# A change to a kernel

A Trainium2 kernel in raw Bass. Each change is traced through the code before it is run; then its result is given, and at the end why.

## The inputs

From the reference program:

~~~python
D_MODEL = 1024
BATCH = 1
SEQ = 256
DEPTH = 1
DEC_BATCH = 8
DEC_SEQ = 1
PAST_LEN = 1024
PAGE_SIZE = 128
CONV_WIDTH = D_MODEL // 4
CONV_K = 3
ATTN_HEAD_DIM = 64
ATTN_HEADS = (D_MODEL - CONV_WIDTH) // ATTN_HEAD_DIM
ATTN_WIDTH = ATTN_HEADS * ATTN_HEAD_DIM
D_MIX = CONV_WIDTH + ATTN_WIDTH
D_IN_PROJ = 3 * CONV_WIDTH + 3 * ATTN_WIDTH
DILATED_PATTERNS = ((128, 1), (512, 4), (2048, 16))
WINDOW_MAX = max(w for w, _ in DILATED_PATTERNS)
ATTN_SCALE = 1.0 / math.sqrt(ATTN_HEAD_DIM)
N_BUCKETS = 32
MAX_DISTANCE = WINDOW_MAX
MEM_TOKENS = 256
MEM_HEADS = 4
MEM_HEAD_DIM = D_MODEL // MEM_HEADS
MEM_WIDTH = MEM_HEADS * MEM_HEAD_DIM
MEM_SCALE = 1.0 / math.sqrt(MEM_HEAD_DIM)
N_EXPERTS = 32
TOP_K = 4
D_FF = D_MODEL
SWIGLU_LIMIT = 7.0
SWIGLU_ALPHA = 1.702
EXPERT_BLOCK = 128
LN_EPS = 1e-5
DEEPNORM_ALPHA = (2 * DEPTH) ** 0.25
DEEPNORM_BETA = (8 * DEPTH) ** -0.25
NEG_INF = -1e30
kernel_name = 'hymba_conv_dilated_attn_moe_decoder_step'
~~~

The reference program's inputs, by name, type and shape:

~~~text
x_prompt: float32 [1, 256, 1024]
x_sample: float32 [8, 1, 1024]
mem_prompt: float32 [1, 256, 1024]
cache_win_k: float32 [1, 8, 1024, 12, 64]
cache_win_v: float32 [1, 8, 1024, 12, 64]
state_conv: float32 [1, 8, 2, 256]
cache_mem_k: float32 [1, 8, 256, 4, 256]
cache_mem_v: float32 [1, 8, 256, 4, 256]
rel_bias_table: float32 [32, 12]
w_in: float32 [1, 1024, 3072]
w_conv: float32 [1, 3, 256]
w_out: float32 [1, 1024, 1024]
ln1_g: float32 [1, 1024]
ln1_b: float32 [1, 1024]
w_mem_q: float32 [1, 1024, 1024]
w_mem_k: float32 [1, 1024, 1024]
w_mem_v: float32 [1, 1024, 1024]
w_mem_o: float32 [1, 1024, 1024]
ln2_g: float32 [1, 1024]
ln2_b: float32 [1, 1024]
w_router: float32 [1, 1024, 32]
b_router: float32 [1, 32]
w_gate_up: float32 [1, 32, 1024, 2048]
b_gate_up: float32 [1, 32, 2048]
w_down: float32 [1, 32, 1024, 1024]
b_down: float32 [1, 32, 1024]
ln3_g: float32 [1, 1024]
ln3_b: float32 [1, 1024]
~~~

## The kernel

This version passes the check below. Parts that the changes do not touch are left out, as marked.

~~~python
import math
from contextlib import ExitStack
import numpy as np
import concourse.bass as bass
from concourse import mybir
F32 = mybir.dt.float32
BF16 = mybir.dt.bfloat16
I32 = mybir.dt.int32
ALU = mybir.AluOpType
ACT = mybir.ActivationFunctionType
AX = mybir.AxisListType
P = 128
D = 1024
DC = D // P
NP_ = 256
NS = 8
T = NP_ + NS
TCH = [(0, P), (P, P), (2 * P, NS)]
CW = 256
H = 12
E = 64
AW = H * E
HP = H // 2
NPROJ = 3 * CW + 3 * AW
MH = 4
MT = 256
NX = 32
TOPK = 4
SLOTS = 64
EPS = 1e-5
ALPHA = 2 ** 0.25
PAST = 1024
PATTERNS = ((128, 1), (512, 4), (2048, 16))
NEG = -1e30
RING = 12
ROWB = (4, 6, 0)
BY_DVE = 5
BY_ACT = (5, 6)
GB0, GC0, HH0, Q0, K0, V0 = 0, 2, 4, 6, 12, 18
def reach(d):
    return sum(1 for w, s in PATTERNS if 0 <= d <= w and d % s == 0)
def bucket(d):
    half = 16
    if d < half:
        return d
    f = np.log(np.float32(d) / np.float32(half)) / np.float32(math.log(2048 / half)) * np.float32(half)
    return min(half + int(f), 31)
def sample_positions():
    pos = [p for p in range(PAST) if reach(PAST - p)]
    return pos
def constants():
# ... lines 52 to 54 left out
    parts["iota"] = np.tile(np.arange(1, SLOTS + 1), (P, 2))
# ... lines 56 to 59 left out
    def column(d):
        c = np.zeros(P)
        c[bucket(max(d, 0))] = 1
        c[32] = math.log(reach(d)) if reach(d) else NEG
        return c
# ... lines 65 to 67 left out
    parts["limit"] = np.tile(np.arange(1, 5) * SLOTS, (P, 1))
# ... lines 69 to 73 left out
CONST, CONST_AT = constants()
NCONST = CONST.shape[1]
def stream():
    s = [("xp", 0), ("mp", 0)] + [("win", i) for i in range(12)]
    for i in range(4):
        s += [("qb", i), ("wk", 2 * i), ("wk", 2 * i + 1), ("wmv", i)]
    s += [("wmk", i) for i in range(4)] + [("wv", b) for b in range(NS)]
    s += [("wout", i) for i in range(4)] + [("wmq", i) for i in range(4)]
    for i in range(4):
        s += [("mqb", i), ("mk", 2 * i), ("mk", 2 * i + 1)]
    s += [("mv", b) for b in range(NS)] + [("wmo", i) for i in range(4)]
    return s
STREAM = stream()
AT = {key: n for n, key in enumerate(STREAM)}
NPRE = len(STREAM)
FILL = {1: 0, 2: 1, 4: 2, 5: 3, 7: 4, 8: 5, 10: 6, 11: 7}
PER_EXPERT = 12
def decoder_layer(nc, x_prompt, x_sample, mem_prompt, cache_win_k, cache_win_v, state_conv, cache_mem_k,
                  cache_mem_v, rel_bias_table, w_in, w_conv, w_out, ln1_g, ln1_b, w_mem_q, w_mem_k, w_mem_v,
                  w_mem_o, ln2_g, ln2_b, w_router, b_router, w_gate_up, b_gate_up, w_down, b_down, ln3_g,
                  ln3_b, const, y_prompt, y_sample, o_wk, o_wv, o_conv, o_mk, o_mv, o_sk, o_sv, o_sconv):
    ctx = ExitStack()
    with ctx:
        def sem(name):
            return ctx.enter_context(nc.semaphore(name))
        ring = ctx.enter_context(nc.sbuf_tensor("ring", [P, RING, 2048], F32))
        ARENA = 28600
        arena = ctx.enter_context(nc.sbuf_tensor("arena", [P, ARENA], F32))
        nswi = ctx.enter_context(nc.sbuf_tensor("nswi", [1, 1], I32))
        ps = ctx.enter_context(nc.psum_tensor("ps", [P, 8, 512], F32))
        psf = ps[:, :, :].rearrange("p b n -> p (b n)")
        scratch_bias = nc.dram_tensor("scratch_bias", [H, P, 384], F32, kind="Internal").ap()
        scratch_q = nc.dram_tensor("scratch_q", [NS, AW], F32, kind="Internal").ap()
        scratch_mq = nc.dram_tensor("scratch_mq", [NS, D], F32, kind="Internal").ap()
        scratch_self = nc.dram_tensor("scratch_self", [NS, H], F32, kind="Internal").ap()
        top = [0]
        def region(n):
            a = top[0]
            top[0] += n
            assert top[0] <= ARENA, top[0]
            return a
        def view(a, *dims):
            n = int(np.prod(dims))
            v = arena[:, a:a + n]
            if len(dims) == 2:
                return v.rearrange("p (a b) -> p a b", a=dims[0])
            if len(dims) == 3:
                return v.rearrange("p (a b c) -> p a b c", a=dims[0], b=dims[1])
            return v
        a_const = region(NCONST)
        cst = view(a_const, NCONST)
        def con(name):
            a, n = CONST_AT[name]
            return cst[:, a:a + n]
# ... lines 128 to 131 left out
        def tiny(n):
            a = cut[0]
            cut[0] += n
            assert cut[0] <= 700
            return small[:, a:a + n]
# ... lines 137 to 193 left out
        xTe = view(m0, DC, P)
# ... lines 195 to 212 left out
        cmax, over, lim4 = view(m2 + 798 + T, 1), view(m2 + 799 + T, 1), view(m2 + 800 + T, 4)
        g3 = view(m2 + 804 + T, 2, D)
        assert m2 + 804 + T + 2 * D <= a_bias + D
        extra = [view(a, 2048) for a in (a_memT, a_memv, a_lg, a_bias + D)]
        yo = view(a_memT, 3, D)
        landed = [sem(f"landed{s}") for s in range(RING)]
        landed_extra = [sem(f"landed_extra{i}") for i in range(4)]
# ... lines 220 to 289 left out
        s_nsw = sem("s_nsw")
# ... lines 291 to 315 left out
        def loads(n):
            return {"wk": 3, "wv": 3, "qb": 0, "mqb": 0}.get(STREAM[n][0], 1)
        def landed_at(n):
            return 16 * sum(loads(m) for m in range(n % RING, n + 1, RING))
        LBASE = [16 * sum(loads(m) for m in range(s, NPRE, RING)) for s in range(RING)]
        def arrived(eng, key):
            n = AT[key]
            if key[0] in ("qb", "mqb"):
                if key[0] == "qb":
                    eng.wait_ge(s_spread, 16 * (key[1] + 1))
                else:
                    eng.wait_ge(s_mq[key[1]], 16)
                return
            eng.wait_ge(landed[n % RING], landed_at(n))
        def slot(key):
            return ring[:, AT[key] % RING, :]
        def quarters(key):
            return slot(key).rearrange("p (k n) -> p k n", k=4)
        def halves(key):
            return slot(key).rearrange("p (k n) -> p k n", k=2)
        DENSE = ["win"] * 6 + ["wmv"] * 2 + ["wmk"] * 2 + ["wout"] * 2 + ["wmq"] * 2 + ["wmo"] * 2
        GROUP0 = {w: DENSE.index(w) for w in ("win", "wmv", "wmk", "wout", "wmq", "wmo")}
        TILE0 = {"win": 0, "wmv": 24, "wmk": 28, "wout": 32, "wmq": 40, "wmo": 48}
        def reader_done(eng, n):
            what, i = STREAM[n]
            if what == "xp":
                eng.wait_ge(s_xT, DC)
            elif what == "mp":
                eng.wait_ge(s_mT, DC)
            elif what in GROUP0:
                if i % 2 == 0:
                    eng.wait_ge(s_half, GROUP0[what] + i // 2 + 1)
                else:
                    per = 2 if what in ("wmv", "wmk") else 4
                    eng.wait_ge(s_dn, TILE0[what] + per * (i // 2 + 1))
            elif what == "qb":
                eng.wait_ge(s_kq, 2 * i + 2)
            elif what == "wk":
                eng.wait_ge(s_kr, i + 1)
            elif what == "mqb":
                if 2 * i < BY_DVE:
                    eng.wait_ge(s_kr2, min(2 * i + 2, BY_DVE))
                if 2 * i + 1 >= BY_DVE:
                    eng.wait_ge(s_kq, NS + 2 * i + 2 - BY_DVE)
            elif what == "mk":
                if i in BY_ACT:
                    eng.wait_ge(s_ka, BY_ACT.index(i) + 1)
                else:
                    eng.wait_ge(s_kr2, min(i, BY_DVE) + 1)
            else:
                eng.wait_ge(s_sav, i // 4 + 1 + (2 if what == "mv" else 0))
        def expert_slot(a, i):
            if i < 4 and a == 0:
                return extra[i]
            return ring[:, (NPRE + (i - 4 if i >= 4 else 8 + i)) % RING, :]
        def expert_landed(a, i):
            if i < 4 and a == 0:
                return landed_extra[i]
            return landed[(NPRE + (i - 4 if i >= 4 else 8 + i)) % RING]
        def item_arrived(eng, it, a, i):
            s = (NPRE + (i - 4 if i >= 4 else 8 + i)) % RING
            if i >= 4:
                eng.wait_ge(landed[s], 32 * it + (16 * a + 16 + LBASE[s]))
            elif a == 1:
                eng.wait_ge(landed[s], 16 * it + (16 + LBASE[s]))
            else:
                eng.wait_ge(landed_extra[i], 16 * it + 16)
        gate_rows = w_gate_up[0]
        down_rows = w_down[0]
        pos = sample_positions()
        assert pos == list(range(0, 512, 16)) + list(range(512, 896, 4)) + list(range(896, PAST))
        block = ctx.enter_context(nc.Block())
        @block.sync
        def _(sp):
            sp.dma_start(ring[:, 0, :].rearrange("p (k n) -> p k n", k=2),
                         x_prompt[0].rearrange("(k p) n -> p k n", p=P)).then_inc(landed[0], 16)
            sp.dma_start(cst, const).then_inc(s_const, 16)
            sp.dma_start(xh[0:NS, 2, :], x_sample.rearrange("b s d -> (b s) d")).then_inc(s_const, 16)
            sp.dma_start(tab[0:NX, :], rel_bias_table).then_inc(s_const, 16)
            sp.dma_start(xh[0:2 * NS, 0, 0:CW], state_conv[0].rearrange("b k c -> (b k) c")).then_inc(s_const, 16)
            for n, (what, i) in enumerate(STREAM):
# ... lines 397 to 402 left out
                if what == "mp":
                    sp.dma_start(two, mem_prompt[0].rearrange("(k p) n -> p k n", p=P)).then_inc(done, 16)
                elif what in GROUP0:
                    w = {"win": w_in, "wmk": w_mem_k, "wmv": w_mem_v, "wout": w_out, "wmq": w_mem_q,
                         "wmo": w_mem_o}[what][0]
                    r0, c0 = 512 * (i % 2), 512 * (i // 2)
                    sp.dma_start(ring[:, n % RING, :].rearrange("p (k n) -> p k n", k=4),
                                 w[r0:r0 + 512, c0:c0 + 512].rearrange("(k p) n -> p k n", p=P)).then_inc(done, 16)
                elif what in ("wk", "wv"):
                    c = (cache_win_k if what == "wk" else cache_win_v)[0, i].rearrange("s h e -> s (h e)")
                    sp.dma_start(two[0:32, 0, 0:AW],
                                 c[0:512].rearrange("(s r) n -> s r n", r=16)[:, 0, :]).then_inc(done, 16)
                    sp.dma_start(two[32:P, 0, 0:AW],
                                 c[512:896].rearrange("(s r) n -> s r n", r=4)[:, 0, :]).then_inc(done, 16)
                    sp.dma_start(two[:, 1, 0:AW], c[896:PAST]).then_inc(done, 16)
                else:
                    c = (cache_mem_k if what == "mk" else cache_mem_v)[0, i].rearrange("m h e -> m (h e)")
                    sp.dma_start(two, c.rearrange("(k p) n -> p k n", p=P)).then_inc(done, 16)
            def expert_load(e, a, i):
                dst, done = expert_slot(a, i), expert_landed(a, i)
                if i < 8:
                    src = gate_rows[bass.ds(e, 1), i * P:(i + 1) * P, :].rearrange("a p n -> (a p) n")
                    sp.dma_start(dst, src).then_inc(done, 16)
                else:
                    src = down_rows[bass.ds(e, 1), (i - 8) * 2 * P:(i - 7) * 2 * P, :].rearrange(
                        "a (k p) n -> p (a k) n", p=P)
                    sp.dma_start(dst.rearrange("p (k n) -> p k n", k=2), src).then_inc(done, 16)
            def item_read(k, i):
                if i < 7:
                    sp.wait_ge(e_wu, 7 * k + (i + 1))
                elif i == 7:
                    sp.wait_ge(e_gu, k + 1)
                elif i < 11:
                    sp.wait_ge(e_du, 3 * k + (i - 7))
                else:
                    sp.wait_ge(e_dn, k + 1)
            def pair_loads(e, it):
                for a in range(2):
                    for i in range(PER_EXPERT):
                        item_read(2 * it + a if i < 4 else 2 * it + (a + 1), i)
                        expert_load(e + a, a, i)
            sp.wait_ge(s_sc, H + MH)
            expert_load(0, 0, 0)
            sp.wait_ge(s_av, H + MH)
            sp.wait_ge(s_mst, 32)
            expert_load(0, 0, 1)
            expert_load(0, 0, 2)
            sp.wait_ge(s_sat, 4)
            expert_load(0, 0, 3)
            for i in range(PER_EXPERT):
                reader_done(sp, NPRE + i - RING)
                expert_load(i // 8, i // 8, (i + 4) % PER_EXPERT)
            for i in range(4, PER_EXPERT):
                item_read(0, i)
                expert_load(1, 1, i)
            with sp.Fori(1, NX // 2) as it:
                pair_loads(it * 2, it - 1)
            sp.wait_ge(s_nsw, 1)
            pairs = sp.value_load(nswi[0:1, 0:1], min_val=16, max_val=80)
            with sp.If(pairs > NX // 2):
                with sp.Fori(NX // 2, pairs) as it:
                    pair_loads((it % 16) * 2, it - 1)
            yp = y_prompt[0].rearrange("(k p) n -> p k n", p=P)
            for t in range(3):
                sp.wait_ge(s_yo, t + 1)
                if t < 2:
                    sp.dma_start(yp[:, t, :], yo[:, t, :]).then_inc(s_yst, 16)
                else:
# ... lines 471 to 476 left out
        def _(pool):
            nc.gpsimd.memset(tab[NX:NX + 1, :], 1.0).then_inc(s_zero, 1)
            pool.wait_ge(s_zero, 1)
            nc.gpsimd.memset(bgu, 0.0).then_inc(s_zero, 1)
            pool.wait_ge(s_const, 64)
            pool.wait_ge(s_zero, 2)
            nc.gpsimd.tensor_copy(tab8[0:NX + 1, :].rearrange("p (b h) -> p b h", b=NS),
                                  tab[0:NX + 1, :].unsqueeze(1).broadcast_to((NX + 1, NS, H))).then_inc(s_zero, 1)
            pool.dma_start(bgu[0:NX, :], b_gate_up[0]).then_inc(s_par, 16)
            with nc.allow_non_contiguous_dma(reason="columns of small parameters"):
                for k in range(3):
                    pool.dma_start(wc[:, k, :], w_conv[0, k].rearrange("(c p) -> p c", p=P)).then_inc(s_par, 16)
                for g, b, gc, bc in ((ln1_g, ln1_b, gcol[0], bcol[0]), (ln2_g, ln2_b, gcol[1], bcol[1])):
                    pool.dma_start(gc, g[0].rearrange("(c p) -> p c", p=P)).then_inc(s_par, 16)
                    pool.dma_start(bc, b[0].rearrange("(c p) -> p c", p=P)).then_inc(s_par, 16)
                pool.dma_start(brc[0:NX, :], b_router[0].rearrange("(e a) -> e a", a=1)).then_inc(s_par, 16)
            pool.dma_start(o_sconv[0, :, 0, :], state_conv[0, :, 1, :]).then_inc(s_stored, 16)
            pool.wait_ge(s_bt_out, 1)
            pool.dma_start(scratch_bias, lg[0:H, 0, 0:384].unsqueeze(1).broadcast_to((H, P, 384))).then_inc(s_bscr, 16)
            pool.wait_ge(s_bscr, 16)
            pool.dma_start(bias, bass.AP(scratch_bias.tensor, P - 1, [[383, P], [P * 384, H], [1, 256]])).then_inc(
                s_bias, 16)
            def spread(kind, src, width, i, done):
                n = AT[(kind, i)]
                reader_done(pool, n - RING)
                dst = ring[:, n % RING, 0:2 * width].rearrange("p (b n) -> p b n", b=2)
                pool.dma_start(dst, src[2 * i:2 * i + 2].unsqueeze(0).broadcast_to((P, 2, width))).then_inc(
                    done, 16)
            def products(kq, kk, width, b):
                arrived(pool, (kq, b // 2))
                arrived(pool, (kk, b))
                q = slot((kq, b // 2))[:, (b % 2) * width:(b % 2 + 1) * width]
                k = halves((kk, b))[:, :, 0:width]
                nc.gpsimd.tensor_tensor(k, k, q.unsqueeze(1).broadcast_to((P, 2, width)), ALU.mult).then_inc(
                    s_kq, 1)
# ... lines 512 to 556 left out
        def _(act):
# ... lines 558 to 560 left out
            def dense_out(n, dst, width, scale=1.0):
                act.wait_ge(s_dn, n + 1)
                nc.scalar.activation(dst, ps[:, n % 4, 0:width], ACT.Copy, scale=scale).then_inc(s_dn_out, 1)
            for n in range(24):
                dense_out(n, proj[:, n, :], T, 0.125 if Q0 <= n < K0 else 1.0)
            def expo(h, wide_):
                act.wait_ge(s_nm, h + 1)
                b = h % 2
                parts = ((0, 256), (256, 512)) if wide_ else ((0, 128), (128, 384))
                for c, (a, z) in enumerate(parts):
                    src = ps[:, 4 + b, a:z] if wide_ else lg[:, b, a:z]
                    nc.scalar.activation(lg[:, b, a:z], src, ACT.Exp, bias=nm[:, b, c:c + 1],
                                         accum_out=sm[:, b, c:c + 1]).then_inc(s_ex, 1)
            def pt_out(h, n):
                act.wait_ge(s_pt, h + 1)
                if h >= 2:
                    act.wait_ge(s_av, h - 1)
                nc.scalar.copy(pt[:, h % 2, 0:n], ps[:, 6, 0:n]).then_inc(s_pt_out, 1)
            def av_out(h):
                act.wait_ge(s_av, h + 1)
                r = E * (h % 2)
                nc.scalar.copy(mixT[r:r + E, 2 + h // 2, 0:NP_], ps[r:r + E, 7, 0:NP_]).then_inc(s_av_out, 1)
# ... lines 583 to 596 left out
            def sample_exp(k, n, own_score):
                act.wait_ge(s_snm, k + 1)
                nc.scalar.activation(es[0:n, 0:256], ps[0:n, 4, 0:256], ACT.Exp, bias=ssm[0:n, 2:3],
                                     accum_out=ssm[0:n, 3:4]).then_inc(s_sex, 1)
                if own_score:
                    nc.scalar.activation(es[0:n, 256:257], ssm[0:n, 0:1], ACT.Exp,
                                         bias=ssm[0:n, 2:3]).then_inc(s_sex, 1)
            def sample_av_out(k, width):
                for g in range(2):
                    act.wait_ge(s_sav, 2 * k + g + 1)
                    nc.scalar.copy(avs[:, g, 0:width], psf[:, 2048 + 1024 * g:2048 + 1024 * g + width]).then_inc(
                        s_sav_out, 1)
            def layer_norm(k):
                for t, (_, n) in enumerate(TCH):
                    act.wait_ge(s_var, 3 * k + t + 1)
                    nc.scalar.activation(rstd[0:n, t, 0:1], rstd[0:n, t, 0:1], ACT.Sqrt).then_inc(s_sq, 1)
                    if k < 2:
                        act.wait_ge(s_mr, 3 * k + t + 1)
                        nc.scalar.activation(xh[0:n, t, :], psf[0:n, 512 * ROWB[t]:512 * ROWB[t] + D], ACT.Identity,
                                             bias=mv[0:n, t, 1:2], scale=rstd[0:n, t, 1:2]).then_inc(s_xh, 1)
                if k == 2:
                    return
                for c in range(0, DC, 2):
                    act.wait_ge(s_lt, DC * k + c + 1)
                    nc.scalar.activation(xT[:, c, :], ps[:, c % 4, 0:T], ACT.Identity, bias=bcol[k][:, c:c + 1],
                                         scale=gcol[k][:, c:c + 1]).then_inc(s_lt_out, 1)
            def key_sum(b):
                act.wait_ge(s_kq, NS + b - BY_DVE + 1)
                for c in range(2):
                    for h in range(MH):
                        v = halves(("mk", b))[:, c, MT * h:MT * h + MT]
                        to = (c * NS + b) * MH + h
                        ins = nc.scalar.activation(v, v, ACT.Copy, accum_out=ssc[:, to:to + 1])
                ins.then_inc(s_ka, 1)
            sample_exp(0, NS * H, True)
            sample_av_out(0, AW)
            act.wait_ge(s_par, 16 * 9)
            act.wait_ge(s_mst, 32)
            layer_norm(0)
            for n in range(40, 48):
                dense_out(n, mqT[:, n - 40, :], T, 1.0 / 16)
            for h in range(H, H + MH + 2):
# ... lines 639 to 642 left out
                if h >= H + 2:
                    act.wait_ge(s_av, h - 1)
                    j = h - 2 - H
                    nc.scalar.copy(mixT[:, 2 * j:2 * j + 2, 0:NP_],
# ... lines 647 to 653 left out
            for t, (_, n) in enumerate(TCH):
                act.wait_ge(s_x2, t + 1)
                b = (4, 6, 2)[t]
                nc.scalar.copy(xh[0:n, t, :], psf[0:n, 512 * b:512 * b + D]).then_inc(s_x2_out, 1)
            act.wait_ge(s_rt_out, 3)
            nc.scalar.activation(rex, rex, ACT.Exp).then_inc(s_gex, 1)
            act.wait_ge(s_nsw, 1)
            act.sem_inc(e_yb, 1)
            act.sem_inc(e_at_out, 1)
            pairs = act.value_load(nswi[0:1, 0:1], min_val=16, max_val=80)
            act.wait_ge(e_gx, 1)
            nc.scalar.copy(xTe, ps[:, 6:8, :].rearrange("p b (c n) -> p (b c) n", n=P)).then_inc(e_gx_out, 1)
            with act.Fori(0, pairs) as it:
                for a in range(2):
                    act.wait_ge(e_g2, 2 * it + (a + 1))
                    nc.scalar.activation(sg_, g2, ACT.Sigmoid, scale=1.702).then_inc(e_sig, 1)
                    if a == 1:
                        act.wait_ge(e_gx, it + 2)
                        nc.scalar.copy(xTe, ps[:, 6:8, :].rearrange("p b (c n) -> p (b c) n", n=P)).then_inc(
                            e_gx_out, 1)
                    act.wait_ge(e_at, 2 * it + (a + 2))
                    nc.scalar.copy(actT, ps[:, 2, :].rearrange("p (q n) -> p q n", q=4)).then_inc(e_at_out, 1)
                act.wait_ge(e_dn, 2 * it + 2)
                nc.scalar.copy(yb, ps[:, 4:6, :]).then_inc(e_yb, 1)
            layer_norm(2)
        @block.vector
        def _(dve):
            own = [0]
            def link(ins):
                own[0] += 1
                ins.then_inc(dve_own, 1)
                dve.wait_ge(dve_own, own[0])
            dve.wait_ge(s_const, 64)
            for c in range(DC):
                dve.wait_ge(s_mT, c + 1)
                nc.vector.tensor_copy(memT[:, c, :], ps[:, 4 + c % 4, 0:MT]).then_inc(s_mT_out, 1)
            nc.vector.tensor_copy(beforeb, con("before")).then_inc(s_low, 1)
            nc.vector.tensor_copy(onesb, con("ones")).then_inc(s_low, 1)
            dve.wait_ge(s_bt, 1)
# ... lines 693 to 714 left out
            def rows_out(k, dst, n, width):
                b = (4, 4, 6, 4, 6, 4, 6)[k] if k < 7 else 4
                dve.wait_ge(s_nat, k + 1)
                nc.vector.tensor_copy(dst, psf[0:n, 512 * b:512 * b + width]).then_inc(s_nat_out, 1)
# ... lines 719 to 744 left out
            def head_norm(h, parts):
                b = h % 2
                dve.wait_ge(s_ex, 2 * h + 2)
                link(nc.vector.reciprocal(rs[:, b, :], sm[:, b, :]))
                for c, (a, z) in enumerate(parts):
                    ins = nc.vector.tensor_scalar(lg[:, b, a:z], lg[:, b, a:z], rs[:, b, c:c + 1], None, ALU.mult)
                    ins.then_inc(s_pn, 1)
            def key_sums(kk, width, heads, b, n_products, done):
                dve.wait_ge(s_kq, n_products)
                n = width // heads
                src = halves((kk, b))[:, :, 0:width].rearrange("p c (h e) -> p c h e", e=n)
                dst = ssc[:, 0:2 * NS * heads].rearrange("p (c b h) -> p c b h", c=2, b=NS)[:, :, b, :]
                nc.vector.tensor_reduce(dst, src, AX.X, ALU.add).then_inc(done, 1)
            def key_scores(b):
                arrived(dve, ("mqb", b // 2))
                arrived(dve, ("mk", b))
                for c in range(2):
                    for h in range(MH):
                        k = halves(("mk", b))[:, c, MT * h:MT * h + MT]
                        q = slot(("mqb", b // 2))[:, (b % 2) * D + MT * h:(b % 2) * D + MT * h + MT]
                        to = (c * NS + b) * MH + h
                        ins = nc.vector.tensor_tensor_reduce(k, k, q, 1.0, 0.0, ALU.mult, ALU.add,
                                                             ssc[:, to:to + 1])
                ins.then_inc(s_kr2, 1)
# ... lines 769 to 818 left out
            def residual(n0):
                for n in range(n0, n0 + DC):
                    dve.wait_ge(s_dn, n + 1)
                    x = xT[:, n - n0, :]
                    nc.vector.scalar_tensor_tensor(x, x, ALPHA, ps[:, n % 4, 0:T], ALU.mult, ALU.add).then_inc(
                        s_dn_out, 1)
            def layer_norm(k):
                def rows(t):
                    return psf[0:TCH[t][1], 512 * ROWB[t]:512 * ROWB[t] + D]
                def stats_of(t):
                    n = TCH[t][1]
                    dve.wait_ge(s_ln, 3 * k + t + 1)
                    for j in range(2):
                        own[0] += 1
                        nc.vector.bn_stats(stats[0:n, t, 6 * j:6 * j + 6], ps[0:n, ROWB[t] + j, :]).then_inc(
                            dve_own, 1)
                    dve.wait_ge(dve_own, own[0])
                    link(nc.vector.bn_aggr(mv[0:n, t, :], stats[0:n, t, :]))
                    nc.vector.tensor_scalar(rstd[0:n, t, 0:1], mv[0:n, t, 1:2], EPS, None, ALU.add).then_inc(s_var, 1)
                def scale_of(t):
                    n = TCH[t][1]
                    dve.wait_ge(s_sq, 3 * k + t + 1)
                    link(nc.vector.reciprocal(rstd[0:n, t, 1:2], rstd[0:n, t, 0:1]))
                    if k < 2:
                        nc.vector.scalar_tensor_tensor(mv[0:n, t, 1:2], mv[0:n, t, 0:1], -1.0, rstd[0:n, t, 1:2],
                                                       ALU.mult, ALU.mult).then_inc(s_mr, 1)
                def centred(t):
                    n = TCH[t][1]
                    nc.vector.scalar_tensor_tensor(yo[0:n, t, :], rows(t), mv[0:n, t, 0:1], g3[0:n, 0, :],
                                                   ALU.subtract, ALU.mult).then_inc(s_g3d, 1)
                def finished(t):
                    n = TCH[t][1]
                    dve.wait_ge(s_g3d, t + 1)
                    nc.vector.scalar_tensor_tensor(yo[0:n, t, :], yo[0:n, t, :], rstd[0:n, t, 1:2], g3[0:n, 1, :],
                                                   ALU.mult, ALU.add).then_inc(s_yo, 1)
# ... lines 854 to 881 left out
            def mem_head_max(h):
                b = h % 2
                dve.wait_ge(s_sc, h + 1)
                link(nc.vector.tensor_reduce(mx[:, b, :], ps[:, 4 + b, :].rearrange("p (c m) -> p c m", c=2), AX.X,
                                             ALU.max))
                dve.wait_ge(s_pt, h - 1)
                nc.vector.tensor_scalar(nm[:, b, :], mx[:, b, :], -1.0, None, ALU.mult).then_inc(s_nm, 1)
# ... lines 889 to 918 left out
            nc.vector.tensor_copy(lgt[:, 0:2, :], ps[:, 1, 0:2 * NX].rearrange("p (t e) -> p t e", t=2)).then_inc(
                dve_own, 1)
            nc.vector.tensor_copy(lgt[0:NS, 2, :], ps[0:NS, 1, 2 * NX:3 * NX]).then_inc(dve_own, 1)
            dve.wait_ge(dve_own, own[0])
            for t in range(3):
# ... lines 924 to 932 left out
            for t in range(3):
                own[0] += 1
                nc.vector.tensor_tensor_scan(cum[:, t, :], con("ones")[:, 0:NX], eqm[:, t, :], left[:, t:t + 1],
                                             ALU.mult, ALU.add).then_inc(dve_own, 1)
            dve.wait_ge(dve_own, own[0])
            link(nc.vector.scalar_tensor_tensor(cum, cum, float(TOPK), eqm, ALU.is_le, ALU.mult))
            nc.vector.tensor_tensor(msk, cum, gtm, ALU.add).then_inc(s_rt_out, 1)
            nc.vector.tensor_tensor(rex, lgt, wide(top8[:, :, 0:1]), ALU.subtract).then_inc(s_rt_out, 1)
            dve.wait_ge(s_rt_out, 2)
            dve.wait_ge(s_rt, 3)
            own[0] += 2
            nc.vector.scalar_tensor_tensor(posm[:, 0:2, :], ps[:, 1, 128:192].rearrange("p (t e) -> p t e", t=2),
                                           1.0, msk[:, 0:2, :], ALU.add, ALU.mult).then_inc(dve_own, 1)
            nc.vector.scalar_tensor_tensor(posm[0:NS, 2:3, :], ps[0:NS, 1, 192:224].unsqueeze(1), 1.0,
                                           msk[0:NS, 2:3, :], ALU.add, ALU.mult).then_inc(dve_own, 1)
            dve.wait_ge(dve_own, own[0])
            four = (P, 3, 2, SLOTS)
            iota4 = con("iota").rearrange("p (a s) -> p a s", a=2).unsqueeze(1).broadcast_to(four)
            def select(q):
                nc.vector.tensor_tensor(Sel, iota4, posm[:, :, bass.ds(q, 2)].unsqueeze(3).broadcast_to(four),
                                        ALU.is_equal).then_inc(e_sel, 1)
            def pick_biases(q):
                nc.vector.tensor_copy(selE, ident[:, bass.ds(q, 2)].unsqueeze(2).broadcast_to((P, 2, SLOTS))
                                      ).then_inc(e_sb, 1)
            def advance(q, n):
                dve.wait_ge(e_sel, n)
                nc.vector.tensor_tensor(SelG, Sel, gat[:, :, bass.ds(q, 2)].unsqueeze(3).broadcast_to(four),
                                        ALU.mult).then_inc(e_selg, 1)
                nc.vector.tensor_scalar(posm[:, :, bass.ds(q, 2)], posm[:, :, bass.ds(q, 2)], -float(SLOTS), None,
                                        ALU.add).then_inc(e_pos, 1)
            select(0)
            link(nc.vector.tensor_reduce(cmax[0:1, :], ps[0:1, 1, 224:256], AX.X, ALU.max))
            link(nc.vector.tensor_scalar(lim4[0:1, :], con("limit")[0:1, :], cmax[0:1, :], None, ALU.is_lt))
            link(nc.vector.tensor_reduce(over[0:1, :], lim4[0:1, :], AX.X, ALU.add))
            nc.vector.tensor_scalar(nswi[0:1, 0:1], over[0:1, :], 16.0, 16.0, ALU.mult, ALU.add).then_inc(s_nsw, 1)
            pick_biases(0)
            dve.wait_ge(s_gex, 1)
            link(nc.vector.tensor_tensor(rex, rex, msk, ALU.mult))
            link(nc.vector.tensor_reduce(rsum, rex, AX.X, ALU.add))
            link(nc.vector.reciprocal(rsum, rsum))
            nc.vector.tensor_tensor(gat, rex, wide(rsum.unsqueeze(2)), ALU.mult).then_inc(s_rt_out, 1)
            dve.wait_ge(s_rt_out, 4)
# ... lines 975 to 978 left out
            for half in range(2):
                nc.vector.tensor_copy(SelT[0:NX, half, :], ps[0:NX, 3, 0:T]).then_inc(s_rt_out, 1)
            def clamp(k):
                dve.wait_ge(e_gu, k + 1)
                nc.vector.tensor_scalar(g2, ps[:, 0, :], 7.0, None, ALU.min).then_inc(e_g2, 1)
                dve.wait_ge(e_act, k + 1)
                nc.vector.tensor_scalar(u2, ps[:, 1, :], 7.0, -7.0, ALU.min, ALU.max).then_inc(e_u2, 1)
            def swiglu(k):
                dve.wait_ge(e_u2, k + 2)
                nc.vector.scalar_tensor_tensor(u2, u2, 1.0, g2, ALU.add, ALU.mult).then_inc(e_mul, 1)
                dve.wait_ge(e_mul, k + 1)
                dve.wait_ge(e_sig, k + 1)
                dve.wait_ge(e_at, k + 1)
                nc.vector.tensor_tensor(act_, u2, sg_, ALU.mult).then_inc(e_act, 1)
            def add_scattered(n):
                dve.wait_ge(e_y_out, DC * n + 1)
                for c in range(DC):
                    dve.wait_ge(e_y, DC * n + (c + 1))
                    nc.vector.tensor_tensor(xT[:, c, :], xT[:, c, :], ps[:, 2 + c % 2, 0:T], ALU.add).then_inc(
                        e_y_out, 1)
            dve.wait_ge(s_alpha, 1)
# ... lines 1000 to 1023 left out
        def _(pe):
# ... lines 1025 to 1071 left out
            def columns(x):
                return [(lambda n: ps[:, n % 4, 0:T],
                         lambda w, k, kk, j=j: w[:, k, P * j:P * j + P],
                         lambda w, k, kk: x[:, kk, :]) for j in range(4)]
            def token_rows(x):
                return [(lambda n: ps[:, n % 4, :],
                         lambda w, k, kk, m=m: x[:, kk, P * m:P * m + P],
                         lambda w, k, kk: w[:, k, :]) for m in range(2)]
# ... lines 1080 to 1082 left out
            def turn(k, src, col, n, chunks):
                b = (4, 4, 6, 4, 6, 4, 6)[k] if k < 7 else 4
                if k in (3, 4, 5, 6):
                    pe.wait_ge(s_nat_out, k - 1)
                for c in range(chunks):
                    ins = tp(psf[0:n, 512 * b + P * c:512 * b + P * c + P], src[:, c, col:col + n], ident)
                ins.then_inc(s_nat, 1)
# ... lines 1090 to 1098 left out
            def scores(h):
                r, c, b = E * (h % 2), h // 2, 4 + h % 2
                if h >= 2:
                    pe.wait_ge(s_nm, h - 1)
                q = proj[r:r + E, Q0 + c, :]
                k = proj[r:r + E, K0 + c, :]
                mm(ps[:, b, 0:P], q[:, 0:P], k[:, 0:P], start=True, stop=True)
                mm(ps[:, b, P:3 * P], q[:, P:2 * P], k[:, 0:2 * P], start=True, stop=True).then_inc(s_sc, 1)
            def probs_turned(h):
                pe.wait_ge(s_pn, 2 * h + 2)
                if h >= 1:
                    pe.wait_ge(s_pt_out, h)
                for j in range(3):
                    ins = tp(ps[:, 6, P * j:P * j + P], lg[:, h % 2, P * j:P * j + P], ident)
                ins.then_inc(s_pt, 1)
            def values(h):
                pe.wait_ge(s_pt_out, h + 1)
                if h >= 1:
                    pe.wait_ge(s_av_out, h)
                r = E * (h % 2)
                v = vnat[:, :, E * h:E * h + E]
                mm(ps[r:r + E, 7, 0:P], v[:, 0, :], pt[:, h % 2, 0:P], start=True, stop=True)
                mm(ps[r:r + E, 7, P:NP_], v[:, 0, :], pt[:, h % 2, P:NP_], start=True, stop=False)
                mm(ps[r:r + E, 7, P:NP_], v[:, 1, :], pt[:, h % 2, NP_:NP_ + P], start=False,
                   stop=True).then_inc(s_av, 1)
# ... lines 1124 to 1253 left out
            def x2_rows(t):
                (t0, n), b = TCH[t], (4, 6, 2)[t]
                for c in range(DC):
                    ins = tp(psf[0:n, 512 * b + P * c:512 * b + P * c + P], xT[:, c, t0:t0 + n], ident)
                ins.then_inc(s_x2, 1)
# ... lines 1259 to 1276 left out
            def gather():
                for c in range(DC):
                    for t, (_, n) in enumerate(TCH):
                        ins = mm(ps[:, 6 + c // 4, P * (c % 4):P * (c % 4) + P], xh[0:n, t, P * c:P * c + P],
                                 Sel[0:n, t].rearrange("p a s -> p (a s)"), start=(t == 0), stop=(t == 2))
                ins.then_inc(e_gx, 1)
            pe.wait_ge(s_x2_out, 3)
            pe.wait_ge(e_sel, 1)
            gather()
            pe.wait_ge(s_rt_out, 4)
            for t, (t0, n) in enumerate(TCH):
                ins = tp(ps[0:NX, 3, t0:t0 + n], gat[0:n, t, :], ident[0:n, 0:n])
            ins.then_inc(s_rt, 1)
            pe.wait_ge(s_nsw, 1)
            def gate_up(it, a):
                first = True
                for c in range(-1, 8):
                    if c >= 0:
                        item_arrived(pe, it, a, c)
                        w, x = expert_slot(a, c), xTe[:, c, SLOTS * a:SLOTS * a + SLOTS]
                    else:
                        w, x = bgu, selE[:, a, :]
                    for gu in range(2):
                        for j in range(2):
                            ins = mm(ps[64 * j:64 * j + 64, gu, :], x,
                                     w[:, D * gu + 512 * j:D * gu + 512 * j + 512], start=(c < 0), stop=(c == 7),
                                     skip_group_check=True)
                    if 0 <= c < 7:
                        ins.then_inc(e_wu, 1)
                ins.then_inc(e_gu, 1)
            def turn_act(it, a):
                for q in range(4):
                    ins = tp(ps[:, 2, P * q:P * q + P], act_[:, P * q:P * q + P], ident)
                ins.then_inc(e_at, 1)
            def down(it, a):
                for i in range(4):
                    item_arrived(pe, it, a, 8 + i)
                    w = expert_slot(a, 8 + i).rearrange("p (k n) -> p k n", k=2)
                    for kk in range(2):
                        m = 2 * i + kk
                        x = actT[:, m % 4, 64 * (m // 4):64 * (m // 4) + 64]
                        for j in range(2):
                            half = j if a == 0 else 1 - j
                            ins = mm(ps[64 * j:64 * j + 64, 4 + half, :], x, w[:, kk, 512 * half:512 * half + 512],
                                     start=(m == 0), stop=(m == 7), skip_group_check=True)
                    ins.then_inc(e_du if i < 3 else e_dn, 1)
            def scatter():
                for c in range(DC):
                    half = c // 4
                    if c >= 2:
                        pe.wait_ge(e_y_out, scattered[0] + c)
                    mm(ps[:, 2 + c % 2, 0:T], yb[:, half, P * (c % 4):P * (c % 4) + P], SelT[:, half, :],
                       start=True, stop=True).then_inc(e_y, 1)
            scattered = [0]
            pe.sem_inc(e_at, 1)
            pairs = pe.value_load(nswi[0:1, 0:1], min_val=16, max_val=80)
            pe.wait_ge(s_par, 16 * 9)
            with pe.Fori(0, pairs) as it:
                scattered[0] = DC * it
                pe.wait_ge(e_gx_out, it + 1)
                pe.wait_ge(e_sb, it + 1)
                pe.wait_ge(e_u2, 2 * it + 1)
                gate_up(it, 0)
                pe.wait_ge(s_first, 16)
                pe.wait_ge(s_rt_out, 6)
                pe.wait_ge(s_alpha, 1)
                pe.wait_ge(e_yb, it + 1)
                pe.wait_ge(e_st_out, 3 * it + 1)
                pe.wait_ge(e_at_out, 2 * it + 1)
                scatter()
                pe.wait_ge(e_y_out, DC * it + (DC + 1))
                pe.wait_ge(e_selg, it + 1)
                for t, (t0, n) in enumerate(TCH):
                    ins = tp(ps[:, 3, t0:t0 + n], SelG[0:n, t].rearrange("p a s -> p (a s)"), ident[0:n, 0:n])
                ins.then_inc(e_st, 1)
                pe.wait_ge(e_act, 2 * it + 2)
                turn_act(it, 0)
                pe.wait_ge(e_at_out, 2 * it + 2)
                down(it, 0)
                pe.wait_ge(e_u2, 2 * it + 2)
                gate_up(it, 1)
                pe.wait_ge(e_sel, it + 2)
                gather()
                pe.wait_ge(e_act, 2 * it + 3)
                turn_act(it, 1)
                pe.wait_ge(e_at_out, 2 * it + 3)
                down(it, 1)
            scattered[0] = DC * pairs
            pe.wait_ge(e_yb, pairs + 1)
            pe.wait_ge(e_st_out, 3 * pairs + 1)
            scatter()
            pe.wait_ge(e_y_out, DC * pairs + (DC + 1))
            layer_norm(2)
_INS = ["x_prompt", "x_sample", "mem_prompt", "cache_win_k", "cache_win_v", "state_conv", "cache_mem_k",
# ... lines 1371 to 1373 left out
_OUTS = [(1, NP_, D), (NS, 1, D), (1, 1, NP_, H, E), (1, 1, NP_, H, E), (1, 1, 2, CW), (1, 1, MT, MH, D // MH),
         (1, 1, MT, MH, D // MH), (1, NS, 1, H, E), (1, NS, 1, H, E), (1, NS, 2, CW)]
def kernel(**inputs):
# ... lines 1377 to 1382 left out
    for name in _INS:
        a = _np.ascontiguousarray(inputs[name])
        arrays[f"in_{name}_dram"] = a
        args.append(nc.dram_tensor(f"in_{name}_dram", a.shape, _mybir.dt.from_np(a.dtype), kind="ExternalInput").ap())
    arrays["shape_constants"] = CONST
    args.append(nc.dram_tensor("shape_constants", CONST.shape, _mybir.dt.float32, kind="ExternalInput").ap())
    for i, shape in enumerate(_OUTS):
        args.append(nc.dram_tensor(f"out_{i}_dram", shape, _mybir.dt.float32, kind="ExternalOutput").ap())
# ... lines 1391 to 1394 left out
~~~

## The check

Each version is built for the chip and then run in the instruction-level simulator with its race detector on. The run must end, and the outputs must be finite and agree with the reference within bounds. A version can fail by a data race, a semaphore race, a deadlock, NaN or inf, wrong values, a read of memory that it has not written, or a refusal by the build. The simulator fills memory that was never written with NaN and refuses most reads of bytes that still belong to an earlier tile.

## Change 1, to the kernel above

~~~diff
--- before.py
+++ after.py
@@ -88,6 +88,8 @@
 NPRE = len(STREAM)
 FILL = {1: 0, 2: 1, 4: 2, 5: 3, 7: 4, 8: 5, 10: 6, 11: 7}
 PER_EXPERT = 12
+ESLOTS = 16
+ROUND = 4 * PER_EXPERT
 def decoder_layer(nc, x_prompt, x_sample, mem_prompt, cache_win_k, cache_win_v, state_conv, cache_mem_k,
                   cache_mem_v, rel_bias_table, w_in, w_conv, w_out, ln1_g, ln1_b, w_mem_q, w_mem_k, w_mem_v,
                   w_mem_o, ln2_g, ln2_b, w_router, b_router, w_gate_up, b_gate_up, w_down, b_down, ln3_g,
@@ -99,7 +101,7 @@
         ring = ctx.enter_context(nc.sbuf_tensor("ring", [P, RING, 2048], F32))
         ARENA = 28600
         arena = ctx.enter_context(nc.sbuf_tensor("arena", [P, ARENA], F32))
-        nswi = ctx.enter_context(nc.sbuf_tensor("nswi", [1, 1], I32))
+        nswi = ctx.enter_context(nc.sbuf_tensor("nswi", [1, 2], I32))
         ps = ctx.enter_context(nc.psum_tensor("ps", [P, 8, 512], F32))
         psf = ps[:, :, :].rearrange("p b n -> p (b n)")
         scratch_bias = nc.dram_tensor("scratch_bias", [H, P, 384], F32, kind="Internal").ap()
@@ -364,22 +366,15 @@
                     eng.wait_ge(s_kr2, min(i, BY_DVE) + 1)
             else:
                 eng.wait_ge(s_sav, i // 4 + 1 + (2 if what == "mv" else 0))
-        def expert_slot(a, i):
-            if i < 4 and a == 0:
-                return extra[i]
-            return ring[:, (NPRE + (i - 4 if i >= 4 else 8 + i)) % RING, :]
-        def expert_landed(a, i):
-            if i < 4 and a == 0:
-                return landed_extra[i]
-            return landed[(NPRE + (i - 4 if i >= 4 else 8 + i)) % RING]
-        def item_arrived(eng, it, a, i):
-            s = (NPRE + (i - 4 if i >= 4 else 8 + i)) % RING
-            if i >= 4:
-                eng.wait_ge(landed[s], 32 * it + (16 * a + 16 + LBASE[s]))
-            elif a == 1:
-                eng.wait_ge(landed[s], 16 * it + (16 + LBASE[s]))
-            else:
-                eng.wait_ge(landed_extra[i], 16 * it + 16)
+        def expert_slot(m):
+            m %= ESLOTS
+            return extra[m] if m < 4 else ring[:, (NPRE + m - 4) % RING, :]
+        def expert_landed(m):
+            m %= ESLOTS
+            return landed_extra[m] if m < 4 else landed[(NPRE + m - 4) % RING]
+        def item_arrived(eng, r, m):
+            base = 0 if m % ESLOTS < 4 else LBASE[(NPRE + m % ESLOTS - 4) % RING]
+            eng.wait_ge(expert_landed(m), 48 * r + (16 * (m // ESLOTS) + 16 + base))
         gate_rows = w_gate_up[0]
         down_rows = w_down[0]
         pos = sample_positions()
@@ -418,8 +413,9 @@
                 else:
                     c = (cache_mem_k if what == "mk" else cache_mem_v)[0, i].rearrange("m h e -> m (h e)")
                     sp.dma_start(two, c.rearrange("(k p) n -> p k n", p=P)).then_inc(done, 16)
-            def expert_load(e, a, i):
-                dst, done = expert_slot(a, i), expert_landed(a, i)
+            def item_load(e0, m):
+                e, i = e0 + m // PER_EXPERT, m % PER_EXPERT
+                dst, done = expert_slot(m), expert_landed(m)
                 if i < 8:
                     src = gate_rows[bass.ds(e, 1), i * P:(i + 1) * P, :].rearrange("a p n -> (a p) n")
                     sp.dma_start(dst, src).then_inc(done, 16)
@@ -427,7 +423,8 @@
                     src = down_rows[bass.ds(e, 1), (i - 8) * 2 * P:(i - 7) * 2 * P, :].rearrange(
                         "a (k p) n -> p (a k) n", p=P)
                     sp.dma_start(dst.rearrange("p (k n) -> p k n", k=2), src).then_inc(done, 16)
-            def item_read(k, i):
+            def item_read(k0, m):
+                k, i = k0 + m // PER_EXPERT, m % PER_EXPERT
                 if i < 7:
                     sp.wait_ge(e_wu, 7 * k + (i + 1))
                 elif i == 7:
@@ -436,32 +433,34 @@
                     sp.wait_ge(e_du, 3 * k + (i - 7))
                 else:
                     sp.wait_ge(e_dn, k + 1)
-            def pair_loads(e, it):
-                for a in range(2):
-                    for i in range(PER_EXPERT):
-                        item_read(2 * it + a if i < 4 else 2 * it + (a + 1), i)
-                        expert_load(e + a, a, i)
+            def round_loads(e0, before):
+                for m in range(ROUND):
+                    if m < ESLOTS:
+                        item_read(before, m + ROUND - ESLOTS)
+                    else:
+                        item_read(before + 4, m - ESLOTS)
+                    item_load(e0, m)
             sp.wait_ge(s_sc, H + MH)
-            expert_load(0, 0, 0)
+            item_load(0, 0)
             sp.wait_ge(s_av, H + MH)
             sp.wait_ge(s_mst, 32)
-            expert_load(0, 0, 1)
-            expert_load(0, 0, 2)
+            item_load(0, 1)
+            item_load(0, 2)
             sp.wait_ge(s_sat, 4)
-            expert_load(0, 0, 3)
-            for i in range(PER_EXPERT):
+            item_load(0, 3)
+            for i in range(RING):
                 reader_done(sp, NPRE + i - RING)
-                expert_load(i // 8, i // 8, (i + 4) % PER_EXPERT)
-            for i in range(4, PER_EXPERT):
-                item_read(0, i)
-                expert_load(1, 1, i)
-            with sp.Fori(1, NX // 2) as it:
-                pair_loads(it * 2, it - 1)
-            sp.wait_ge(s_nsw, 1)
-            pairs = sp.value_load(nswi[0:1, 0:1], min_val=16, max_val=80)
-            with sp.If(pairs > NX // 2):
-                with sp.Fori(NX // 2, pairs) as it:
-                    pair_loads((it % 16) * 2, it - 1)
+                item_load(0, 4 + i)
+            for m in range(ESLOTS, ROUND):
+                item_read(0, m - ESLOTS)
+                item_load(0, m)
+            with sp.Fori(1, NX // 4) as r:
+                round_loads(r * 4, (r - 1) * 4)
+            sp.wait_ge(s_nsw, 2)
+            rounds = sp.value_load(nswi[0:1, 1:2], min_val=8, max_val=40)
+            with sp.If(rounds > NX // 4):
+                with sp.Fori(NX // 4, rounds) as r:
+                    round_loads((r % 8) * 4, (r - 1) * 4)
             yp = y_prompt[0].rearrange("(k p) n -> p k n", p=P)
             for t in range(3):
                 sp.wait_ge(s_yo, t + 1)
@@ -657,7 +656,7 @@
                 nc.scalar.copy(xh[0:n, t, :], psf[0:n, 512 * b:512 * b + D]).then_inc(s_x2_out, 1)
             act.wait_ge(s_rt_out, 3)
             nc.scalar.activation(rex, rex, ACT.Exp).then_inc(s_gex, 1)
-            act.wait_ge(s_nsw, 1)
+            act.wait_ge(s_nsw, 2)
             act.sem_inc(e_yb, 1)
             act.sem_inc(e_at_out, 1)
             pairs = act.value_load(nswi[0:1, 0:1], min_val=16, max_val=80)
@@ -965,6 +964,7 @@
             link(nc.vector.tensor_scalar(lim4[0:1, :], con("limit")[0:1, :], cmax[0:1, :], None, ALU.is_lt))
             link(nc.vector.tensor_reduce(over[0:1, :], lim4[0:1, :], AX.X, ALU.add))
             nc.vector.tensor_scalar(nswi[0:1, 0:1], over[0:1, :], 16.0, 16.0, ALU.mult, ALU.add).then_inc(s_nsw, 1)
+            nc.vector.tensor_scalar(nswi[0:1, 1:2], over[0:1, :], 8.0, 8.0, ALU.mult, ALU.add).then_inc(s_nsw, 1)
             pick_biases(0)
             dve.wait_ge(s_gex, 1)
             link(nc.vector.tensor_tensor(rex, rex, msk, ALU.mult))
@@ -1287,13 +1287,13 @@
             for t, (t0, n) in enumerate(TCH):
                 ins = tp(ps[0:NX, 3, t0:t0 + n], gat[0:n, t, :], ident[0:n, 0:n])
             ins.then_inc(s_rt, 1)
-            pe.wait_ge(s_nsw, 1)
-            def gate_up(it, a):
-                first = True
+            pe.wait_ge(s_nsw, 2)
+            def gate_up(r, k):
+                a = k % 2
                 for c in range(-1, 8):
                     if c >= 0:
-                        item_arrived(pe, it, a, c)
-                        w, x = expert_slot(a, c), xTe[:, c, SLOTS * a:SLOTS * a + SLOTS]
+                        item_arrived(pe, r, PER_EXPERT * k + c)
+                        w, x = expert_slot(PER_EXPERT * k + c), xTe[:, c, SLOTS * a:SLOTS * a + SLOTS]
                     else:
                         w, x = bgu, selE[:, a, :]
                     for gu in range(2):
@@ -1304,19 +1304,19 @@
                     if 0 <= c < 7:
                         ins.then_inc(e_wu, 1)
                 ins.then_inc(e_gu, 1)
-            def turn_act(it, a):
+            def turn_act():
                 for q in range(4):
                     ins = tp(ps[:, 2, P * q:P * q + P], act_[:, P * q:P * q + P], ident)
                 ins.then_inc(e_at, 1)
-            def down(it, a):
+            def down(r, k):
                 for i in range(4):
-                    item_arrived(pe, it, a, 8 + i)
-                    w = expert_slot(a, 8 + i).rearrange("p (k n) -> p k n", k=2)
+                    item_arrived(pe, r, PER_EXPERT * k + 8 + i)
+                    w = expert_slot(PER_EXPERT * k + 8 + i).rearrange("p (k n) -> p k n", k=2)
                     for kk in range(2):
                         m = 2 * i + kk
                         x = actT[:, m % 4, 64 * (m // 4):64 * (m // 4) + 64]
                         for j in range(2):
-                            half = j if a == 0 else 1 - j
+                            half = j if k % 2 == 0 else 1 - j
                             ins = mm(ps[64 * j:64 * j + 64, 4 + half, :], x, w[:, kk, 512 * half:512 * half + 512],
                                      start=(m == 0), stop=(m == 7), skip_group_check=True)
                     ins.then_inc(e_du if i < 3 else e_dn, 1)
@@ -1329,14 +1329,15 @@
                        start=True, stop=True).then_inc(e_y, 1)
             scattered = [0]
             pe.sem_inc(e_at, 1)
-            pairs = pe.value_load(nswi[0:1, 0:1], min_val=16, max_val=80)
+            rounds = pe.value_load(nswi[0:1, 1:2], min_val=8, max_val=40)
             pe.wait_ge(s_par, 16 * 9)
-            with pe.Fori(0, pairs) as it:
+            def pair(r, j):
+                it = 2 * r + j
                 scattered[0] = DC * it
                 pe.wait_ge(e_gx_out, it + 1)
                 pe.wait_ge(e_sb, it + 1)
                 pe.wait_ge(e_u2, 2 * it + 1)
-                gate_up(it, 0)
+                gate_up(r, 2 * j)
                 pe.wait_ge(s_first, 16)
                 pe.wait_ge(s_rt_out, 6)
                 pe.wait_ge(s_alpha, 1)
@@ -1350,17 +1351,21 @@
                     ins = tp(ps[:, 3, t0:t0 + n], SelG[0:n, t].rearrange("p a s -> p (a s)"), ident[0:n, 0:n])
                 ins.then_inc(e_st, 1)
                 pe.wait_ge(e_act, 2 * it + 2)
-                turn_act(it, 0)
+                turn_act()
                 pe.wait_ge(e_at_out, 2 * it + 2)
-                down(it, 0)
+                down(r, 2 * j)
                 pe.wait_ge(e_u2, 2 * it + 2)
-                gate_up(it, 1)
+                gate_up(r, 2 * j + 1)
                 pe.wait_ge(e_sel, it + 2)
                 gather()
                 pe.wait_ge(e_act, 2 * it + 3)
-                turn_act(it, 1)
+                turn_act()
                 pe.wait_ge(e_at_out, 2 * it + 3)
-                down(it, 1)
+                down(r, 2 * j + 1)
+            with pe.Fori(0, rounds) as r:
+                for j in range(2):
+                    pair(r, j)
+            pairs = 2 * rounds
             scattered[0] = DC * pairs
             pe.wait_ge(e_yb, pairs + 1)
             pe.wait_ge(e_st_out, 3 * pairs + 1)
~~~

### Trace

1. The hunks in order:
   - New constants `ESLOTS = 16` and `ROUND = 48`.
   - `nswi` grows from [1, 1] to [1, 2] int32.
   - `expert_slot`, `expert_landed` and `item_arrived` take a flat item number `m`. They touch `extra[0..3]`, the 12 ring slots, `landed_extra` and `landed`.
   - `item_load`, `item_read` and `round_loads` on SP replace the per-pair versions, with waits on `e_wu`, `e_gu`, `e_du`, `e_dn`.
   - SP start-up loads and both SP loops are rewritten; SP reads `nswi[0:1, 1:2]` after `s_nsw` 2.
   - ACT waits for `s_nsw` 2.
   - DVE gains a second `tensor_scalar` into `nswi[0:1, 1:2]`.
   - PE: `gate_up`, `turn_act` and `down` change arguments; the loop runs over rounds of two pairs.

2. Constants and names. 48 items over 16 slots is three full turns, so item m of every round meets slot m % 16. `expert_slot(m)` gives `extra[m]` for m % 16 < 4, else ring slot (NPRE + m % 16 - 4) % 12. Residues 4..15 cover twelve consecutive ring slots, each once. No two residues share memory.

3. Start-up loads. Items 0..3 go to `extra[0..3]` behind the same waits as before (`s_sc`, then `s_av` and `s_mst`, then `s_sat`). The loop over `RING` waits `reader_done(sp, NPRE + i - RING)` and loads item 4 + i into slot (NPRE + i) % 12. That slot's last stream entry is NPRE + i - 12, so the wait names the right reader. The old loop put expert 0 items 4..11 and expert 1 items 0..3 in the same slots; items 12..15 are now exactly expert 1 items 0..3.

4. Semaphore values of arrival. For a ring slot the stream leaves `LBASE[s]`; the three loads of round r bring it to LBASE + 48r + 16, + 32 and + 48. `item_arrived` waits `48 * r + (16 * (m // ESLOTS) + 16 + base)`.
   - Item 4, r = 0: LBASE + 16. Item 20: LBASE + 32. Item 36: LBASE + 48.
   - Item 4, r = 1: LBASE + 64, the fourth load.
   - Item 47, r = 7: LBASE + 384, the 24th load.
   - Extra slots use base 0: item 0 waits 16, item 16 waits 32, item 32 waits 48.

   Can two loads in flight share a semaphore and fill a count early, which the Trainium skill's DMA page warns about? Only if SP issues item m + 16 before item m landed. It first waits for PE to have read item m, and PE read it after that full count. The count therefore names one load.

5. Does SP wait for the right reader? `item_read(0, m - ESLOTS)` for m = 16 gives k 0, i 0: `e_wu` >= 1, raised by the last matmul on chunk 0 of expert 0. m = 23 releases item 7: `e_gu` >= 1. m = 24..26 release items 8..10: `e_du` 1..3. m = 27 releases item 11: `e_dn` >= 1. m = 28 releases item 12: k 1, i 0, `e_wu` >= 8; PE raises seven per expert, so 8 is expert 1 chunk 0. m = 47 releases item 31: k 2, i 7, `e_gu` >= 3.
   Round 1, `before` = 0: m = 0 releases item 32, k 2, i 8: `e_du` >= 7, the first of expert 2. m = 3 releases item 35: `e_dn` >= 3. m = 4 releases item 36: `e_wu` >= 22. m = 15 releases item 47: `e_dn` >= 4. m = 16 uses `before + 4` = 4 with item 0: `e_wu` >= 29, the first of expert 4. Round 7, m = 47: k = 28 + 2 = 30, i 7, `e_gu` >= 31. Each matches the previous occupant of its slot. The tensor-engine page states that matmuls complete in program order, so one increment on the last matmul covers its group.

6. Can SP and PE wait on each other? SP issues in item order, and item n needs only that item n - 16 was read. PE needs an expert's 12 items and consumes in the same order. When PE wants item n, every earlier item is consumed, so SP has been free to issue through n. At r = 1, m = 0 only item 32 of round 0 must be read, with items 33..47 already issued. There is no cycle.

7. Does the earlier reuse of `extra` meet another user? Formerly `extra[0]` was refilled after `e_dn` >= 1; now item 16 arrives after `e_wu` >= 1. These bytes already hold weights until that read, so the earlier tenants of each `extra` slot (memory keys, memory values, `lg`, bias) were finished before the first item was loaded into that slot. `g3` ends at or below `a_bias + D`, where `extra[3]` starts. `yo` lies on `a_memT` and is written by `centred` in `layer_norm(2)`, behind `s_ln`, which PE raises only after its loop; every extra load has been awaited by PE by then.

8. Layout of weights. Items 32..35 are down rows and land in `extra[0..3]`. Both `item_load` and `down` rearrange the [P, 2048] view as "(k n)" with k = 2; an extra view has the same 2048 columns as a ring slot. In `down`, `m = 2 * i + kk` is assigned only after `item_arrived` and `expert_slot` used `PER_EXPERT * k + 8 + i`, so no index is spoiled.

9. Expert numbers. PE pair j of round r has it = 2r + j and experts 2it and 2it + 1 = 4r + 2j and 4r + 2j + 1; the flat k is 2j or 2j + 1. SP loads `e0 + m // 12` with e0 = 4r, or `(r % 8) * 4` in later passes, so e stays within 0..31. `a = k % 2` keeps the `xTe` and `selE` halves and the bank order in `down`. PE waits on `e_gx_out`, `e_u2`, `e_act`, `e_at_out`, `e_yb` keep their values: r = 0, j = 1 gives it = 1, and the last it is 15 for 8 rounds.

10. The loop count. `over` was passed through `link`, so its value is complete before both `tensor_scalar` reads. over = 0 gives 16 and 8; over = 4 gives 80 and 40, inside the bounds. Thus pairs = 2 × rounds on every engine, and the tail `pairs = 2 * rounds` agrees. SP and PE read column 1 after `s_nsw` 2, which the second write raises. ACT reads column 0 after 2. If a left-out DVE line waits for 1, the first write alone meets it, and the second touches other bytes. Those lines (1000 to 1023) are left out.

11. Expressions on registers. `7 * k + (i + 1)` over a nested affine value was already built on SP, as was `(it % 16) * 2`; `DC * it` with it = 2r + j is the same form on PE. SBUF grows by four bytes in a partition. The Trainium skill does not say anything about register limits for this, and none is visible.

12. Weighing: no step left a fault open. The riskiest new access is the early refill of an `extra` slot, such as item 16 over item 0 while expert 0 is still running; `item_read(0, m - ESLOTS)` with its `e_wu` value closes it, and the arrival count of step 4 separates the three loads. The remaining doubt is the builder's handling of nested loop expressions and the left-out loop bodies. The forecast is that the version passes.

Verdict before the run: it passes the check (chance of passing: 88 in 100).

### Result

The version passed the check.

## Why change 1 passed

A near version deadlocked:

~~~text
DeadlockException: Deadlock detected!
simulate(): machine quiescent with 24 timeline(s) still parked — deadlock:
  Core 0: PE waits for SP, SP waits for PE.
  The program has branches, so an instruction said to be still to come may never run.
  Core 0: PE is stuck at I-3774 (Matmult, kernel.py:1320): landed6 (Sem106) is 96 and must be >= 288. SP I-258 (DMACopy, kernel.py:421) would add 16, but SP is stuck at it; 7 more instructions would add to it.
  Core 0: SP is stuck at I-258 (DMACopy, kernel.py:421): e_du (Sem207) is 0 and must be >= 1. PE I-3777 (Matmult, kernel.py:1320) would add 1, but comes 3 instructions after I-3774, where PE is stuck; 11 more instructions woul
~~~

From that version to this one:

~~~diff
--- before.py
+++ after.py
@@ -1332,11 +1332,11 @@
             rounds = pe.value_load(nswi[0:1, 1:2], min_val=8, max_val=40)
             pe.wait_ge(s_par, 16 * 9)
-            def pair(r, n):
-                it = 2 * r + n
+            def pair(r, j):
+                it = 2 * r + j
                 scattered[0] = DC * it
                 pe.wait_ge(e_gx_out, it + 1)
                 pe.wait_ge(e_sb, it + 1)
                 pe.wait_ge(e_u2, 2 * it + 1)
-                gate_up(r, 2 * n)
+                gate_up(r, 2 * j)
                 pe.wait_ge(s_first, 16)
                 pe.wait_ge(s_rt_out, 6)
@@ -1354,7 +1354,7 @@
                 turn_act()
                 pe.wait_ge(e_at_out, 2 * it + 2)
-                down(r, 2 * n)
+                down(r, 2 * j)
                 pe.wait_ge(e_u2, 2 * it + 2)
-                gate_up(r, 2 * n + 1)
+                gate_up(r, 2 * j + 1)
                 pe.wait_ge(e_sel, it + 2)
                 gather()
@@ -1362,8 +1362,8 @@
                 turn_act()
                 pe.wait_ge(e_at_out, 2 * it + 3)
-                down(r, 2 * n + 1)
+                down(r, 2 * j + 1)
             with pe.Fori(0, rounds) as r:
-                for n in range(2):
-                    pair(r, n)
+                for j in range(2):
+                    pair(r, j)
             pairs = 2 * rounds
             scattered[0] = DC * pairs
~~~

The place where it could most easily have broken is an ordinary Python name inside `pair`. Halfway through its body stands `for t, (t0, n) in enumerate(TCH):`, the loop that turns `SelG`. It rebinds `n`, and since `TCH` ends with `(2 * P, NS)`, `n` is 8 afterwards. This version names the pair index `j`, in `def pair(r, j):`. No line in `pair` binds `j`; the `j` loops in `gate_up` and `down` are local to those functions.

The near version named it `n`. `it` and the first `gate_up(r, 2 * n)` came before the loop and were right, but `down(r, 2 * n)` was then called with 16. Its first item was 12 × 16 + 8 = 200, whose residue 8 selects ring slot (74 + 4) % 12 = 6. `LBASE[6]` is 80, so with r = 0 the wait was 16 × 12 + 16 + 80 = 288. The message has `landed6` at 96 and a need of 288; the right item, 8, needs 96. SP in turn waited for `e_du` >= 1, which I-3777, the fourth matmul of that same group, raises.

The scoping rule comes from Python and the printed code; the numbers agree with the message.

On a chip. No chip run of this version is shown, and a pass in the simulator leaves that open.

The trace in hindsight. The forecast was right. The recount confirms the arrival values of step 4, the reader values of step 5 and the loop bounds of step 10. Those steps carry the ring protocol, but the risk that the near version exposes was passed over: step 9 says "the flat k is 2j or 2j + 1" without following the index past the loop over `TCH`. Step 8 checked a reused name, `m` in `down`, but not those in `pair`. The result settles for the simulator the doubt in steps 11 and 12 about nested loop expressions, and the left-out DVE lines of step 10. Step 7 leaned on PE's `layer_norm`, whose body is left out.

To carry over. When a loop body becomes a function with an index parameter, check every loop target inside that body, tuple targets included, for the parameter's name before its later uses.
